# Hybrid layer with pooling, forget-gate attention, cross-attention and PEER experts

A Trainium2 kernel in raw Bass, and a series of changes to it. Each change is traced through the code, then its result is given.

Projection weights stream as items of CW = 512 columns, each cut into CH = 8 chunks that SP loads into the RING = 4 slots of `raw`. ACT rounds a chunk into `w_hi`, GpSimd (even chunks) and DVE (odd chunks) put the remainder into `w_lo`, and PE sums the products in one half of `acc`, which is then copied out. Counting semaphores order this ring: `raw_landed`, `hi_done`, `lo_even` and `lo_odd`, `chunk_used` and `acc_free`. PE transposes the normalized tokens through `misc`, with `tr_ready`, `tr_hi` and `tr_lo` between PE, ACT and DVE. In the last phase SP loads the PEER query weights into `praw`, DVE selects the 16 best keys, and GpSimd gathers the expert rows that DVE and PE combine.

## The inputs

The reference program's inputs, by name, type and shape:

~~~text
x: float32 [1, 256, 2048]
mem: float32 [1, 256, 2048]
mix_norm: float32 [1, 2048]
w_in: float32 [1, 2048, 4104]
b_forget: float32 [1, 8]
pool_w: float32 [1, 4, 256, 256]
pool_scale: float32 [1, 1024]
w_out: float32 [1, 2048, 2048]
xattn_norm: float32 [1, 2048]
mem_norm: float32 [1, 2048]
xattn_wq: float32 [1, 2048, 2048]
xattn_wk: float32 [1, 2048, 2048]
xattn_wv: float32 [1, 2048, 2048]
xattn_wo: float32 [1, 2048, 2048]
peer_norm: float32 [1, 2048]
peer_wq: float32 [1, 2048, 2048]
peer_sub_keys: float32 [1, 8, 2, 128, 128]
peer_u: float32 [1, 16384, 2048]
peer_v: float32 [1, 16384, 2048]
final_norm: float32 [2048]
~~~

## The kernel

This version passes the check below. Parts that the changes do not touch are left out, as marked.

~~~python
import concourse.bass as bass
from concourse import mybir
from contextlib import ExitStack
class Steps:
    def __init__(self, engine, semaphore, passed=None):
        self.engine, self.semaphore, self.passed, self.n = engine, semaphore, passed, 0
    def __call__(self, instruction, apart=False):
        instruction.then_inc(self.semaphore, 1)
        self.n, self.steps = self.n + 1, self.steps + 1
        self.engine.wait_ge(self.semaphore, self.n)
        if apart:
            self.engine.sem_inc(self.passed, 1)
    steps = 0
    def enter(self, i, per_turn):
        self.start, self.steps, self.per_turn = self.n, 0, per_turn
        self.n = i * per_turn + self.start
    def leave(self, turns):
        assert self.steps == self.per_turn, (self.steps, self.per_turn)
        self.n = self.start + turns * self.per_turn
def hybrid_layer(
    nc: bass.Bass, x, mem, mix_norm, w_in, b_forget, pool_w, pool_scale, w_out, xattn_norm, mem_norm,
    xattn_wq, xattn_wk, xattn_wv, xattn_wo, peer_norm, peer_wq, peer_sub_keys, peer_u, peer_v,
    final_norm, out,
):
    F32, F32R, BF16, U32 = mybir.dt.float32, mybir.dt.float32r, mybir.dt.bfloat16, mybir.dt.uint32
    ALU, ACT, AX = mybir.AluOpType, mybir.ActivationFunctionType, mybir.AxisListType
    P = 128
    S, D = x.shape[1], x.shape[2]
    TT = S // P
    KT = D // P
    PW = pool_scale.shape[1]
    FH = b_forget.shape[1]
    FD = (D - PW) // FH
    WINDOWS = (2, 4, 8, 16)
    GT = PW // len(WINDOWS) // P
    XH = 4
    XT = D // XH // P
    XSCALE, FSCALE = float(D // XH) ** -0.5, float(FD) ** -0.5
    PH = peer_sub_keys.shape[1]
    KEYS = peer_sub_keys.shape[3]
    TOP = 16
    EPS = 1e-6
    LOW, MASKED = -3.0e38, -1.0e30
    assert TT == 2 and FD == P and XT == 4 and KEYS == P and S == mem.shape[1]
    CW, KC = 512, 2
    CH = KT // KC
    RING = 4
    HALF = CH // 2
    CT = CW // P
    assert HALF == RING
    ITEMS = {}
# ... lines 52 to 55 left out
    LAST = at - 1
    T_IN = (PW + 2 * (D - PW)) // CW
    GROUPS = TT * PH
    def rows(w):
        return w.rearrange("o (k p) n -> p (o k) n", p=P)
    base = 16512
    KB = 1024
# ... lines 63 to 66 left out
    def put(name, shape, dt, offset=None):
        size = 4 if dt != BF16 else 2
        for n in shape[1:]:
            size *= n
        if offset is None:
            offset, small[0] = small[0], small[0] + (size + 31) // 32 * 32
        return nc.alloc_sbuf_tensor_at(name, shape, dt, offset=offset)
# ... lines 74 to 77 left out
    SLOTS = 3 * RING
# ... lines 79 to 123 left out
    NG = 4 * KT + PW // P
    gain_rows = put("gain_rows", [NG, P], F32)
    gains = put("gains", [P, NG], F32)
    G_MIX, G_MEM, G_X, G_PEER, G_POOL = 0, KT, 2 * KT, 3 * KT, 4 * KT
# ... lines 128 to 163 left out
    acts = put("acts", [P, 2, TOP], F32)
    wts = put("wts", [P, 2, TOP], F32)
    diag = put("diag", [P, 4, P], F32, at_f + 14 * KB)
    assert small[0] <= 229344, small[0]
    w_in_r, w_k_r, w_v_r, w_out_r = rows(w_in), rows(xattn_wk), rows(xattn_wv), rows(w_out)
    w_q_r, w_o_r, w_peer_r = rows(xattn_wq), rows(xattn_wo), rows(peer_wq)
    u_rows, v_rows = peer_u.rearrange("o n d -> (o n) d"), peer_v.rearrange("o n d -> (o n) d")
    with ExitStack() as ctx:
        acc = ctx.enter_context(nc.psum_tensor("acc", [P, 2, 2, CW], F32))
        misc = ctx.enter_context(nc.psum_tensor("misc", [P, 4, CW], F32))
        def sem(name):
            return ctx.enter_context(nc.semaphore(name))
        mem_landed, small_landed, pool_landed = sem("mem_landed"), sem("small_landed"), sem("pool_landed")
        sk_landed, pgain_landed, fgain_landed, out_landed = sem("sk_landed"), sem("pgain_landed"), sem("fgain_landed"), sem("out_landed")
        x_landed = [sem(f"x_landed{t}") for t in range(TT)]
        raw_landed = [sem(f"raw_landed{s}") for s in range(RING)]
        hi_done, lo_even, lo_odd, chunk_used = sem("hi_done"), sem("lo_even"), sem("lo_odd"), sem("chunk_used")
        acc_free, head_done, head_read = sem("acc_free"), sem("head_done"), sem("head_read")
        peer_landed, peer_used = [sem(f"peer_landed{s}") for s in range(SLOTS)], sem("peer_used")
        consts, gains_T, gains_ready, wf_hi_done, wf_ready = sem("consts"), sem("gains_T"), sem("gains_ready"), sem("wf_hi_done"), sem("wf_ready")
        inv_ready = sem("inv_ready")
        squares, var_ready, root_ready, rstd_ready = sem("squares"), sem("var_ready"), sem("root_ready"), sem("rstd_ready")
        normed_ready = [sem(f"normed_ready{t}") for t in range(TT)]
        tr_ready, tr_hi, tr_lo = sem("tr_ready"), sem("tr_hi"), sem("tr_lo")
        f_done, fa_ready, fl_ready, cum_ready = sem("f_done"), sem("fa_ready"), sem("fl_ready"), sem("cum_ready")
        diff_ready, poolT_done = sem("diff_ready"), sem("poolT_done")
        qk_done, qk_read, fneg_ready, fexp_done, fp_ready = sem("qk_done"), sem("qk_read"), sem("fneg_ready"), sem("fexp_done"), sem("fp_ready")
        pT_done, pT_copied, fo_done, fo_hi, fo_lo = sem("pT_done"), sem("pT_copied"), sem("fo_done"), sem("fo_hi"), sem("fo_lo")
        h_copied = sem("h_copied")
        xs_done, xneg_ready, xexp_done, xp_ready = sem("xs_done"), sem("xneg_ready"), sem("xexp_done"), sem("xp_ready")
        xpT_done, xpT_copied, xo_done, xo_hi, xo_lo = sem("xpT_done"), sem("xpT_copied"), sem("xo_done"), sem("xo_hi"), sem("xo_lo")
# ... lines 195 to 205 left out
        def wait_apart(engine, semaphore, value):
            engine.wait_ge(semaphore, value)
            engine.sem_inc(passed, 1)
        HW = CW // 2
        WKC = KC * CW // HW
        FIRST = ITEMS["peer"][0]
        def head_chunk(slot, kt, col, width):
            at = kt * HW + col
            return slot[:, at // CW, at % CW:at % CW + width]
        def xo_bank(u):
            return acc[:, 1, u % 2, :] if u % 4 < 2 else misc[:, u % 4, :]
        PAIRS = KT // 2
        PAIR0 = {"x": 0, "mem": PAIRS, "h1": 2 * PAIRS, "h2": 3 * PAIRS}
        BY_DVE = [2, 5, 8, 11, 12, 13, 14, 15]
        BY_PE = [k for k in range(TOP) if k not in BY_DVE]
        PC = CH * ITEMS["peer"][1]
        AHEAD = 12
        def score_batch(b):
            return (b * HW, HW) if b < 2 else ((b - 1) * CW, CW)
        @block.sync
        def _(sp):
            def item(n, w, i, first=False, chunks=range(CH)):
                for j in chunks:
                    if not (first and j < RING):
                        sp.wait_ge((lo_even, lo_odd)[j % 2], n * HALF + (j // 2 - 1))
                    sp.dma_start(raw[:, j % RING, :, :],
                                 w[:, j * KC:(j + 1) * KC, bass.ts(i, CW)]).then_inc(raw_landed[j % RING], 16)
            for t in range(TT):
                sp.dma_start(h[:, t, :], x[0, t * P:(t + 1) * P, :]).then_inc(x_landed[t], 16)
            n0, _ = ITEMS["in"]
            item(n0, w_in_r, 0, first=True, chunks=range(1))
            for v, r in ((mix_norm, G_MIX), (mem_norm, G_MEM), (xattn_norm, G_X), (peer_norm, G_PEER), (pool_scale, G_POOL)):
                v2 = v.rearrange("o (k p) -> (o k) p", p=P)
                sp.dma_start(gain_rows[r:r + v2.shape[0], :], v2).then_inc(small_landed, 16)
            sp.dma_start(bf[:, :], b_forget.rearrange("o f -> f o")).then_inc(small_landed, 16)
            sp.dma_start(wf[:, :, :], w_in_r[:, :, PW + 3 * FH * P:]).then_inc(small_landed, 16)
            item(n0, w_in_r, 0, first=True, chunks=range(1, CH))
            sp.dma_start(poolw[:, :, :, :], pool_w[0].rearrange("g (c p) d -> p g c d", p=P)).then_inc(pool_landed, 16)
            sp.wait_ge(tr_ready, PAIRS)
            sp.dma_start(normed[:, :, :], mem[0].rearrange("(t p) d -> p t d", p=P)).then_inc(mem_landed, 16)
            with sp.Fori(1, ITEMS["in"][1]) as i:
                item(i, w_in_r, i)
            for name, w in (("k", w_k_r), ("v", w_v_r), ("out", w_out_r), ("q", w_q_r)):
                n0, items = ITEMS[name]
                with sp.Fori(0, items) as i:
                    item(i + n0, w, i)
            n0, items = ITEMS["o"]
            item(n0, w_o_r, 0, chunks=range(HALF))
            sp.wait_ge(xpT_done, XH)
            sp.dma_start(skraw[:, :, :], peer_sub_keys[0].rearrange("h c k d -> k (h c) d")).then_inc(sk_landed, 16)
            item(n0, w_o_r, 0, chunks=range(HALF, CH))
            sp.wait_ge(xo_done, 2 * XH)
            sp.dma_start(peer_gain[:, :], peer_norm[0:1, :].to_broadcast([P, D])).then_inc(pgain_landed, 16)
            with sp.Fori(1, items) as i:
                item(i + n0, w_o_r, i)
            n0, items = ITEMS["peer"]
            for c in range(PC):
                i, j, u = c // CH, c % CH, c % SLOTS
                if c < RING:
                    sp.wait_ge((lo_even, lo_odd)[u % 2], n0 * HALF + (u // 2 - 1))
                elif c < SLOTS:
                    sp.wait_ge(chunk_used, n0 * CH - HALF + (u % RING + 1))
                else:
                    sp.wait_ge(peer_used, c - SLOTS + 1)
                if i == 0:
                    kt = j % HALF * WKC
                    sp.dma_start(praw[:, u, :, :].rearrange("p k (a c) -> p (k a) c", c=HW),
                                 w_peer_r[:, kt:kt + WKC, j // HALF * HW:(j // HALF + 1) * HW]).then_inc(peer_landed[u], 16)
                else:
                    sp.dma_start(praw[:, u, :, :], w_peer_r[:, j * KC:(j + 1) * KC, i * CW:(i + 1) * CW]).then_inc(peer_landed[u], 16)
            sp.wait_ge(scores_ready, items)
            sp.dma_start(final_gain[:, :], final_norm.rearrange("(o d) -> o d", o=1).to_broadcast([P, D])).then_inc(fgain_landed, 16)
            for c in range(TT):
                for half in range(2):
                    sp.wait_ge((y_scaled, y_ready)[half], c + 1)
                    cols = slice(half * D // 2, (half + 1) * D // 2)
                    sp.dma_start(out[0, c * P:(c + 1) * P, cols], y_out[:, c, cols]).then_inc(out_landed, 16)
            sp.wait_ge(out_landed, 16 * 2 * TT)
        @block.gpsimd
        def _(pool):
# ... lines 286 to 289 left out
            def low_parts(n, half, chunks=None):
                for j in chunks or range(half * HALF, half * HALF + HALF, 2):
                    pool.wait_ge(hi_done, n * CH + (j + 1))
                    nc.gpsimd.tensor_tensor(w_lo[:, j % RING, :, :], raw[:, j % RING, :, :],
                                            w_hi[:, j % RING, :, :].bitcast(F32), ALU.subtract).then_inc(lo_even, 1)
            low_parts(0, 0)
            low_parts(0, 1)
# ... lines 297 to 316 left out
            def gather_u(p, q, k, fresh=False):
                if not (fresh and k < 4):
                    wait_apart(pool, dot_done, p * TOP + (k - 3))
                nc.gpsimd.indirect_dma_start(
                    out=u_ring[:, k % 4, :], out_offset=None, in_=u_rows,
                    in_offset=bass.IndirectOffsetOnAxis(ap=idx_u[:, q, k:k + 1], axis=0)).then_inc(u_landed[k % 4], 16)
            def gather_v(g, q, k, fresh=False):
                if not (fresh and k < 4):
                    wait_apart(pool, v_used, g * TOP + (k - 3))
                nc.gpsimd.indirect_dma_start(
                    out=v_ring[:, k % 4, :], out_offset=None, in_=v_rows,
                    in_offset=bass.IndirectOffsetOnAxis(ap=idx_v[:, q, k:k + 1], axis=0)).then_inc(v_landed[k % 4], 16)
            def period(p, q):
                pool.wait_ge(routed, p + 1)
                pool.wait_ge(idx_v_ready, p)
                for k in range(TOP):
                    gather_u(p, q, k)
                    gather_v(p - 1, 1 - q, k)
# ... lines 335 to 351 left out
            for k in range(TOP):
# ... lines 353 to 358 left out
                nc.gpsimd.indirect_dma_start(
                    out=v_ring[:, k % 4, :], out_offset=None, in_=v_rows,
                    in_offset=bass.IndirectOffsetOnAxis(ap=idx_v[:, 1, k:k + 1], axis=0)).then_inc(v_landed[k % 4], 16)
        @block.scalar
        def _(act):
            def high_parts(n, half, first=False, chunks=None):
                for j in chunks or range(half * HALF, half * HALF + HALF):
                    act.wait_ge(raw_landed[j % RING], n * (2 * 16) + 16 * (j // RING + 1))
                    if not first:
                        act.wait_ge(chunk_used, n * CH + (j - RING + 1))
                    nc.scalar.activation(w_hi[:, j % RING, :, :], raw[:, j % RING, :, :], ACT.Copy).then_inc(hi_done, 1)
            def square_sums(src, i, before, fresh=False):
                for t in range(TT):
                    if not fresh:
                        act.wait_ge(squares, before * TT + (t - 1))
                    nc.scalar.activation(junk[:, t, :], src(t), ACT.Square, accum_out=sq[:, t, bass.ds(i, 1)]).then_inc(squares, 1)
            def root(k):
                act.wait_ge(var_ready, k)
                nc.scalar.activation(rt[:, :], ss[:, :], ACT.Sqrt).then_inc(root_ready, 1)
            def pair_hi(pair, bank, hi, kt, gain):
                act.wait_ge(tr_ready, pair + 1)
                for kk in range(2):
                    ins = nc.scalar.activation(hi[:, bass.ds(kt + kk, 1), :], misc[:, bank, kk * S:(kk + 1) * S], ACT.Copy,
                                               scale=gains[:, bass.ds(kt + (gain + kk), 1)])
                ins.then_inc(tr_hi, 1)
            act.wait_ge(zero_ready, 1)
            nc.scalar.activation(rt[:, 0:1], warm[:, :], ACT.Sqrt).then_inc(table_ready, 1)
            act.wait_ge(x_landed[0], 16)
            nc.scalar.activation(normed[:, 0, :], h[:, 0, :], ACT.Square, accum_out=ss[:, 0:1]).then_inc(x_squared, 1)
            act.wait_ge(x_landed[1], 16)
            nc.scalar.activation(normed[:, 1, D // 2:], h[:, 1, D // 2:], ACT.Square, accum_out=sq[:, 1, 1:2]).then_inc(x_squared, 1)
            act.wait_ge(table_ready, 1)
            root(1)
            act.wait_ge(rstd_ready, 1)
            nc.scalar.activation(normed[:, 1, 0:D // 2], h[:, 1, 0:D // 2], ACT.Copy, scale=rstd[:, 1:2]).then_inc(normed_ready[1], 1)
            high_parts(0, 0, first=True, chunks=range(1))
            act.wait_ge(gains_ready, 1)
            for p in range(PAIRS):
                pair_hi(PAIR0["x"] + p, p % 4, t1_hi, 2 * p, G_MIX)
                if p == 0:
                    nc.scalar.activation(normed[:, 1, D // 2:], h[:, 1, D // 2:], ACT.Copy, scale=rstd[:, 1:2]).then_inc(normed_ready[1], 1)
                if p < 3:
                    high_parts(0, 0, first=True, chunks=(p + 1,))
                if p == 5:
                    high_parts(0, 1, chunks=(HALF,))
            high_parts(0, 1, chunks=range(HALF + 1, CH))
            high_parts(1, 0)
            act.wait_ge(small_landed, 16 * 7)
            act.wait_ge(zero_ready, 3)
            nc.scalar.activation(wf_hi[:, :, 0:FH], wf[:, :, :], ACT.Copy).then_inc(wf_hi_done, 1)
            with act.Fori(1, T_IN) as n:
                high_parts(n, 1)
                high_parts(n + 1, 0)
            act.wait_ge(fa_ready, 1)
            nc.scalar.activation(fe[:, :], fa[:, :], ACT.Exp, scale=-1.0).then_inc(act_step, 1)
            act.wait_ge(act_step, 1)
            nc.scalar.activation(fe[:, :], fe[:, :], ACT.Ln, bias=1.0).then_inc(fl_ready, 1)
            act.wait_ge(mem_landed, 16)
            for i in range(4):
                square_sums(lambda t: normed[:, t, i * CW:(i + 1) * CW], i, i, fresh=i == 0)
                high_parts(T_IN, 1, chunks=(HALF + i,))
            root(2)
            high_parts(T_IN + 1, 0)
            act.wait_ge(rstd_ready, 2)
            nc.scalar.activation(normed[:, 1, :], normed[:, 1, :], ACT.Copy, scale=rstd[:, 1:2]).then_inc(normed_ready[1], 1)
            high_parts(T_IN + 1, 1)
            high_parts(T_IN + 2, 0)
            for g in range(len(WINDOWS)):
                act.wait_ge(poolT_done, g + 1)
                for dt in range(GT):
                    col = G_POOL + g * GT + dt
                    ins = nc.scalar.activation(t1_hi[:, g * GT + dt, :], misc[:, g, dt * S:(dt + 1) * S], ACT.Copy,
                                               scale=gains[:, col:col + 1])
                ins.then_inc(tr_hi, 1)
            for p in range(PAIRS):
                act.wait_ge(tr_ready, PAIR0["mem"] + p + 1)
                for kk in range(2):
                    ins = nc.scalar.activation(t2_hi[:, 2 * p + kk, :], misc[:, p % 4, kk * S:(kk + 1) * S], ACT.Copy,
# ... lines 437 to 452 left out
            def fox_hi(f):
                act.wait_ge(fo_done, f + 1)
                nc.scalar.activation(t1_hi[:, PW // P + f, :], misc[:, 2 + f % 2, 0:S], ACT.Copy).then_inc(fo_hi, 1)
            for j in range(CH):
                high_parts(n0 + 3 + (j + HALF) // CH, 1 - j // HALF, chunks=((j + HALF) % CH,))
# ... lines 458 to 464 left out
            def turn_hi(pair0, i, hi, gain):
                for p in range(2):
                    pair_hi(pair0 + 2 * i + p, 2 * (i % 2) + p, hi, 4 * i + 2 * p, gain)
            def residual_items(name, hi, gain, pair0, squares0):
                n0, items = ITEMS[name]
                for i in range(items):
# ... lines 471 to 475 left out
                    act.wait_ge(acc_free, n0 + i + 3)
                    nc.scalar.activation(h[:, :, i * CW:(i + 1) * CW], hs[:, i % 2, :, :], ACT.Copy).then_inc(h_copied, 1)
                    square_sums(lambda t: hs[:, i % 2, t, :], i, i + squares0)
            def x_exps(i):
                q = i % 2
                for t in range(TT):
                    act.wait_ge(xneg_ready, i * TT + t + 1)
                    nc.scalar.activation(xp[:, i, t, :], misc[:, 2 * q + t, 0:S], ACT.Exp, bias=xneg[:, q, t:t + 1],
                                         scale=xfac[:, t:t + 1], accum_out=xsum[:, q, t:t + 1]).then_inc(xexp_done, 1)
# ... lines 485 to 495 left out
            for u in range(2 * XH):
                act.wait_ge(xo_done, u + 1)
                nc.scalar.activation(t1_hi[:, 2 * u:2 * u + 2, :], xo_bank(u).rearrange("p (a s) -> p a s", a=2),
                                     ACT.Copy).then_inc(xo_hi, 1)
            residual_items("o", t2f, G_PEER, PAIR0["h2"], 8)
            n0, items = ITEMS["peer"]
            turn_hi(PAIR0["h2"], ITEMS["o"][1] - 1, t2f, G_PEER)
            root(4)
            def gate_exp(g):
                act.wait_ge(nbest_ready, g + 1)
                nc.scalar.activation(exps[:, :], best[:, :], ACT.Exp, bias=neg_best[:, 0:1],
                                     accum_out=exp_sum[:, 0:1]).then_inc(gexp_done, 1)
            def diagonals(g, q, ks=range(TOP), fresh=False):
                act.wait_ge(wts_ready, g + 1)
                for k in ks:
                    if not fresh:
                        act.wait_ge(v_used, g * TOP + (k - 3))
                    nc.scalar.activation(diag[:, k % 4, :], ident[:, :], ACT.Copy, scale=wts[:, q, k:k + 1]).then_inc(diag_ready, 1)
            def gelu(g, q, c):
                act.wait_ge(dot_done, g * TOP + TOP)
                nc.scalar.activation(acts[:, q, :], dots[:, q, :], ACT.Gelu, scale=rstd[:, c:c + 1]).then_inc(gelu_done, 1)
            def period(p, q, c, second=False, last=False):
                if second:
                    diagonals(p - 1, 1 - q, range(4), fresh=True)
                if not last:
                    gate_exp(p + 1)
                diagonals(p - 1, 1 - q, range(4 if second else 0, TOP))
                gelu(p, q, c)
            def finish(c):
# ... lines 525 to 532 left out
                act.wait_ge(y_rstd, c + 1)
                nc.scalar.activation(y_out[:, c, 0:D // 2], y_out[:, c, 0:D // 2], ACT.Copy, scale=rstd[:, c:c + 1]).then_inc(y_scaled, 1)
            def evacuate_queries(i):
                act.wait_ge(peer_used, i * CH + CH)
                if i >= 2:
                    act.wait_ge(ps_done, TT * i)
                if i == 0:
                    nc.scalar.activation(pq[:, 0, CT // 2:, :], acc[:, 1, 0, :].rearrange("p (c s) -> p c s", s=S), ACT.Copy).then_inc(acc_free, 1)
                    return
                nc.scalar.activation(pq[:, i % 2, :, :], acc[:, (i + 1) % 2, :, :].rearrange("p b (c s) -> p (b c) s", s=S),
                                     ACT.Copy).then_inc(acc_free, 1)
            def peer_scores(b):
                at, width = score_batch(b)
                act.wait_ge(rstd_ready, 4)
                for t in range(TT):
                    act.wait_ge(ps_done, b * TT + t + 1)
                    ins = nc.scalar.activation(scores[:, t, at:at + width], misc[:, 2 * (b % 2) + t, 0:width], ACT.Copy, scale=rstd[:, t:t + 1])
                ins.then_inc(scores_ready, 1)
            act.wait_ge(peer_used, HALF)
            nc.scalar.activation(pq[:, 0, 0:2, P:S], acc[:, 0, 1, 0:2 * P].rearrange("p (c s) -> p c s", s=P), ACT.Copy).then_inc(head_read, 1)
            act.wait_ge(rstd_ready, 4)
            act.wait_ge(ps_done, 2)
            at, width = score_batch(0)
            nc.scalar.activation(scores[:, 1, at:at + width], misc[:, 1, 0:width], ACT.Copy, scale=rstd[:, 1:2]).then_inc(second_scores, 1)
            gate_exp(0)
            evacuate_queries(0)
            peer_scores(1)
            evacuate_queries(1)
            peer_scores(2)
            gate_exp(1)
            evacuate_queries(2)
            peer_scores(3)
# ... lines 565 to 577 left out
            for m, k in enumerate(BY_PE):
                act.wait_ge(v_used, (GROUPS - 1) * TOP + m - 3)
                nc.scalar.activation(diag[:, m % 4, :], ident[:, :], ACT.Copy, scale=wts[:, 1, k:k + 1]).then_inc(diag_ready, 1)
            finish(1)
        @block.vector
        def _(dve):
            step = Steps(dve, dve_step, passed=passed)
            def low_parts(n, half, chunks=None):
                for j in chunks or range(half * HALF + 1, half * HALF + HALF, 2):
                    dve.wait_ge(hi_done, n * CH + (j + 1))
                    nc.vector.tensor_tensor(w_lo[:, j % RING, :, :], raw[:, j % RING, :, :],
                                            w_hi[:, j % RING, :, :].bitcast(F32), ALU.subtract).then_inc(lo_odd, 1)
            def reciprocal_root(k, sums):
                if sums is not None:
                    dve.wait_ge(squares, sums)
                    step(nc.vector.tensor_reduce(ss[:, :], sq[:, :, :], AX.X, ALU.add))
                nc.vector.tensor_scalar(ss[:, :], ss[:, :], 1.0 / D, EPS, ALU.mult, ALU.add).then_inc(var_ready, 1)
                dve.wait_ge(root_ready, k)
                nc.vector.reciprocal(rstd[:, :], rt[:, :]).then_inc(rstd_ready, 1)
                dve.wait_ge(rstd_ready, k)
            def pair_lo(done, count, bank, hi, lo, kt, gain):
                dve.wait_ge(done, count)
                for kk in range(2):
                    ins = nc.vector.scalar_tensor_tensor(
                        lo[:, bass.ds(kt + kk, 1), :], misc[:, bank:bank + 1, kk * S:(kk + 1) * S],
                        gains[:, bass.ds(kt + (gain + kk), 1)], hi[:, bass.ds(kt + kk, 1), :].bitcast(F32),
                        ALU.mult, ALU.subtract)
                ins.then_inc(tr_lo, 1)
            def evacuate(n, q, dst):
                dve.wait_ge(chunk_used, n * CH + CH)
                nc.vector.tensor_copy(dst, acc[:, q, :, :]).then_inc(acc_free, 1)
            def transposed(q):
                return acc[:, q, :, :].rearrange("p b (c s) -> p (b c) s", s=S)
            def evacuate_T(n, q, dst):
                dve.wait_ge(chunk_used, n * CH + CH)
                nc.vector.tensor_copy(dst, transposed(q)).then_inc(acc_free, 1)
            dve.wait_ge(consts, 1)
            dve.sem_inc(acc_free, 2)
            nc.vector.memset(warm[:, :], 0.0).then_inc(zero_ready, 1)
            nc.vector.memset(wf_hi[:, :, :].bitcast(F32), 0.0).then_inc(zero_ready, 1)
            nc.vector.memset(wf_lo[:, :, :].bitcast(F32), 0.0).then_inc(zero_ready, 1)
            dve.wait_ge(x_landed[1], 16)
            step(nc.vector.tensor_tensor_reduce(out=normed[:, 1, 0:D // 2], in0=h[:, 1, 0:D // 2], in1=h[:, 1, 0:D // 2], scale=1.0, scalar=0.0,
# ... lines 621 to 624 left out
            for half in range(2):
                cols = slice(half * D // 2, (half + 1) * D // 2)
                nc.vector.tensor_scalar(normed[:, 0, cols], h[:, 0, cols], rstd[:, 0:1], None, ALU.mult).then_inc(normed_ready[0], 1)
            dve.wait_ge(gains_T, 1)
            nc.vector.tensor_copy(gains[:, :], misc[:, 3, 0:NG]).then_inc(gains_ready, 1)
            dve.wait_ge(gains_ready, 1)
            for p in range(PAIRS):
                pair_lo(tr_hi, PAIR0["x"] + p + 1, p % 4, t1_hi, t1_lo, 2 * p, G_MIX)
                if p in (0, 2):
                    low_parts(0, 0, chunks=(p + 1,))
            low_parts(0, 1)
            low_parts(1, 0, chunks=(1,))
            evacuate_T(0, 0, foxT[:, 0:CT, :])
            low_parts(1, 0, chunks=(3,))
            dve.wait_ge(wf_hi_done, 1)
            dve.wait_ge(zero_ready, 3)
            nc.vector.tensor_tensor(wf_lo[:, :, 0:FH], wf[:, :, :], wf_hi[:, :, 0:FH].bitcast(F32), ALU.subtract).then_inc(wf_ready, 1)
            low_parts(1, 1)
            dve.wait_ge(inv_ready, 1)
            step(nc.vector.reciprocal(inv[:, 0:2, :], inv[:, 0:2, :]))
            low_parts(2, 0, chunks=(1,))
            evacuate_T(1, 1, foxT[:, CT:2 * CT, :])
            low_parts(2, 0, chunks=(3,))
            step(nc.vector.reciprocal(inv[:, 2:4, :], inv[:, 2:4, :]))
            with dve.Fori(1, T_IN // 2) as b:
                for q in range(2):
                    n = b * 2 + q
                    low_parts(n, 1)
                    low_parts(n + 1, 0, chunks=(1,))
                    evacuate_T(n, q, foxT[:, bass.ds(n * CT, CT), :])
                    low_parts(n + 1, 0, chunks=(3,))
            dve.wait_ge(f_done, 1)
            step(nc.vector.tensor_scalar(fz[:, :], misc[0:FH, 0, 0:S], bf[:, 0:1], None, ALU.add))
            nc.vector.scalar_tensor_tensor(fa[:, :], fz[:, :], -1.0, fz[:, :], ALU.mult, ALU.max).then_inc(fa_ready, 1)
            dve.wait_ge(fa_ready, 1)
            step(nc.vector.tensor_scalar(fz[:, :], fz[:, :], 0.0, None, ALU.min))
            def window_diff(g):
                src = foxT[:, g * GT:(g + 1) * GT, :]
                a, b = winA, winB
                step(nc.vector.tensor_copy(a[:, :, pad:], src))
                w = 1
                while w < WINDOWS[g]:
                    step(nc.vector.tensor_tensor(b[:, :, pad:], a[:, :, pad:], a[:, :, pad - w:pad - w + S], ALU.add))
                    a, b, w = b, a, 2 * w
                row = inv[:, g:g + 1, :].to_broadcast([P, GT, S])
                step(nc.vector.tensor_tensor(b[:, :, pad:], a[:, :, pad:], row, ALU.mult))
                nc.vector.tensor_tensor(diff[:, g * GT:(g + 1) * GT, :], b[:, :, pad:], src, ALU.subtract).then_inc(diff_ready, 1)
                dve.wait_ge(diff_ready, len(done_diffs) + 1)
                done_diffs.append(g)
# ... lines 674 to 680 left out
            reciprocal_root(2, 4 * TT)
            nc.vector.tensor_scalar(normed[:, 0, :], normed[:, 0, :], rstd[:, 0:1], None, ALU.mult).then_inc(normed_ready[0], 1)
            low_parts(T_IN + 1, 0, chunks=(1,))
            evacuate(T_IN, 0, foxv[:, :, 0:CW])
# ... lines 685 to 690 left out
            step(nc.vector.tensor_copy(cum_hi[:, :], cum[:, :]))
            nc.vector.tensor_tensor(cum_lo[:, :], cum[:, :], cum_hi[:, :].bitcast(F32), ALU.subtract).then_inc(cum_ready, 1)
            nc.vector.tensor_copy(sel_r[:, :, :], sel[:, :, :]).then_inc(cum_ready, 1)
            low_parts(T_IN + 1, 1)
# ... lines 695 to 720 left out
            def key_items(b):
                for q in range(2):
                    i = b * 2 + q
                    low_parts(i + n0, 1)
                    low_parts(i + (n0 + 1), 0, chunks=(1,))
                    evacuate_T(i + n0, q, memk[:, bass.ds(i * CT, CT), :])
                    low_parts(i + (n0 + 1), 0, chunks=(3,))
# ... lines 728 to 740 left out
            def fox_low(f):
                kt = PW // P + f
                dve.wait_ge(fo_hi, f + 1)
                nc.vector.tensor_tensor(t1_lo[:, kt, :], misc[:, 2 + f % 2, 0:S], t1_hi[:, kt, :].bitcast(F32), ALU.subtract).then_inc(fo_lo, 1)
            n = n0 + 3
            for j in range(CH):
# ... lines 747 to 765 left out
            def turn_lo(pair0, i, hi, lo, gain):
                for p in range(2):
                    pair_lo(tr_hi, pair0 + 4 + 2 * i + p + 1, 2 * (i % 2) + p, hi, lo, 4 * i + 2 * p, gain)
# ... lines 769 to 790 left out
            def x_max(i):
                q = i % 2
                for t in range(TT):
                    dve.wait_ge(xs_done, i * TT + t + 1)
                    step(nc.vector.tensor_reduce(xmax[:, q, t:t + 1], misc[:, 2 * q + t, 0:S], AX.X, ALU.max))
                    nc.vector.tensor_scalar(xneg[:, q, t:t + 1], xmax[:, q, t:t + 1], xfac[:, t:t + 1], -1.0,
                                            ALU.mult, ALU.mult).then_inc(xneg_ready, 1)
            def x_norm(i):
                q = i % 2
                for t in range(TT):
                    dve.wait_ge(xexp_done, i * TT + t + 1)
                    step(nc.vector.reciprocal(xrec[:, q, t:t + 1], xsum[:, q, t:t + 1]))
                    nc.vector.tensor_scalar(xp[:, i, t, :], xp[:, i, t, :], xrec[:, q, t:t + 1], None,
                                            ALU.mult).then_inc(xp_ready, 1)
# ... lines 805 to 818 left out
            def x_turned(hd):
                dve.wait_ge(xpT_done, hd + 1)
                nc.vector.tensor_copy(xpT[:, hd % 2, :, :], misc[:, hd % 2, :].rearrange("p (m s) -> p m s", m=TT)).then_inc(xpT_copied, 1)
            def xo_low(u):
                dve.wait_ge(xo_hi, u + 1)
                nc.vector.tensor_tensor(t1_lo[:, 2 * u:2 * u + 2, :], xo_bank(u).rearrange("p (a s) -> p a s", a=2),
                                        t1_hi[:, 2 * u:2 * u + 2, :].bitcast(F32), ALU.subtract).then_inc(xo_lo, 1)
            x_turned(0)
            x_max(XH - 1)
            x_turned(1)
            x_norm(XH - 1)
            for hd in range(2, XH):
                xo_low(2 * hd - 4)
                xo_low(2 * hd - 3)
                x_turned(hd)
            for u in range(2 * XH - 4, 2 * XH):
                xo_low(u)
            residual_items("o", t2_hi, t2_lo, G_PEER, PAIR0["h2"])
            n0, items = ITEMS["peer"]
            reciprocal_root(4, 3 * 4 * TT)
            dve.wait_ge(head_done, 1)
            nc.vector.tensor_copy(pq[:, 0, 0:2, 0:P], acc[:, 0, 0, 0:2 * P].rearrange("p (c s) -> p c s", s=P)).then_inc(head_read, 1)
            at, width = score_batch(0)
            dve.wait_ge(ps_done, 1)
            nc.vector.tensor_scalar(scores[:, 0, at:at + width], misc[:, 0, 0:width], rstd[:, 0:1], None, ALU.mult).then_inc(first_scores, 1)
            dve.wait_ge(first_scores, 1)
            def top16(rows):
                def each(op, apart):
                    for row in rows[:-1]:
                        op(*row)
                    step(op(*rows[-1]), apart=apart)
                each(lambda values, left, maxima, places: nc.vector.max(maxima[:, 0:8], values), True)
                for values, left, maxima, places in rows:
                    nc.vector.max_index(places[:, 0:8], maxima[:, 0:8], values)
# ... lines 853 to 873 left out
            def gates(g, q):
                dve.wait_ge(gexp_done, g + 1)
                step(nc.vector.reciprocal(exp_rec[:, :], exp_sum[:, :]))
                step(nc.vector.tensor_scalar(gate[:, q, :], exps[:, :], exp_rec[:, 0:1], None, ALU.mult))
            ROUTE_STEPS = 1 + 4 + 1 + 4 + 4 + 2
            def weights(g, q, fresh=False):
                dve.wait_ge(gelu_done, g + 1)
                if not fresh:
                    dve.wait_ge(diag_ready, g * TOP - (TOP - 1))
                nc.vector.tensor_tensor(wts[:, q, :], acts[:, q, :], gate[:, q, :], ALU.mult).then_inc(wts_ready, 1)
            def dot_products(g, q, c, ks, first=False):
                for k in ks:
                    dve.wait_ge(u_landed[k % 4], g * (16 * TOP // 4) + 16 * (k // 4 + 1))
                    if not (first and k == 0):
                        dve.wait_ge(dot_done, g * TOP + k)
                    nc.vector.tensor_tensor_reduce(out=product[:, :], in0=u_ring[:, k % 4, :], in1=hn[:, c, :], scale=1.0, scalar=0.0,
                                                   op0=ALU.mult, op1=ALU.add, accum_out=dots[:, q, k:k + 1]).then_inc(dot_done, 1)
# ... lines 891 to 926 left out
            def two_periods(b, c, next_c, last=False):
                head = b * 2 - c * PH
                period(b * 2, 0, c, c, head + 1)
                period(b * 2 + 1, 1, c, next_c, (head + 2) if next_c == c else 0, last=last)
# ... lines 931 to 951 left out
            HB = PH // 2
# ... lines 953 to 976 left out
        def _(pe):
            def chunk_ready(n, j):
                pe.wait_ge((lo_even, lo_odd)[j % 2], n * HALF + (j // 2 + 1))
            def products(n, q, hi, lo, turned, between={}, ready=None):
                pe.wait_ge(acc_free, n + 1)
                for j in range(CH):
# ... lines 983 to 986 left out
                    for kk in range(KC):
# ... lines 988 to 996 left out
                        else:
                            for t in range(TT):
                                o = acc[:, q, t, :]
                                xh, xl = (a[:, kt, t * P:(t + 1) * P] for a in (hi, lo))
                                nc.tensor.matmul(o, xh, w_hi[:, s, kk, :], start=first, stop=False)
                                nc.tensor.matmul(o, xh, w_lo[:, s, kk, :], start=False, stop=False)
                                ins = nc.tensor.matmul(o, xl, w_hi[:, s, kk, :], start=False, stop=last)
                    ins.then_inc(chunk_used, 1)
                    if j in between:
                        between[j]()
            def transposes(pair, bank, src, free=None, count=0):
                if free is not None:
                    pe.wait_ge(free, count)
                for kk in range(2):
                    for t in range(TT):
                        ins = nc.tensor.transpose(misc[:, bank, kk * S + t * P:kk * S + (t + 1) * P], src(t, kk), ident[:, :])
                ins.then_inc(tr_ready, 1)
            pe.wait_ge(consts, 1)
            pe.wait_ge(small_landed, 16 * 7)
            nc.tensor.transpose(misc[:, 3, 0:NG], gain_rows[:, :], ident[0:NG, 0:NG]).then_inc(gains_T, 1)
            pe.wait_ge(normed_ready[0], 1)
            pe.wait_ge(normed_ready[1], 1)
            pe.wait_ge(gains_ready, 1)
            def normed_pair(p, wait0=None):
                if p == 4:
                    for t in range(TT):
                        pe.wait_ge(normed_ready[t], 2)
                transposes(p, p % 4, lambda t, kk: normed[:, t, (2 * p + kk) * P:(2 * p + kk + 1) * P],
                           None if wait0 is None else tr_lo, (wait0 or 0) + p)
            for p in range(4):
                normed_pair(p)
# ... lines 1028 to 1030 left out
            with pe.Fori(1, T_IN // 2) as b:
                for q in range(2):
                    products(b * 2 + q, q, t1_hi, t1_lo, True)
            pe.wait_ge(wf_ready, 1)
            o = misc[:, 0, 0:S]
            for kt in range(KT):
# ... lines 1037 to 1055 left out
            pe.wait_ge(diff_ready, len(WINDOWS))
            pe.wait_ge(pool_landed, 16)
            for g in range(len(WINDOWS)):
                for dt in range(GT):
# ... lines 1060 to 1097 left out
            def turn(name, pair0, i):
                pe.wait_ge(acc_free, ITEMS[name][0] + i + 3)
                for p in range(2):
                    transposes(None, 2 * (i % 2) + p, lambda t, kk: hs[:, i % 2, t, (2 * p + kk) * P:(2 * p + kk + 1) * P],
                               tr_hi if name == "o" else tr_lo, pair0 + 4 + 2 * i + p - 3)
            def sub_keys():
                pe.wait_ge(sk_landed, 16)
                pe.wait_ge(xo_lo, 2 * XH)
                for p in range(4):
                    for a in range(4):
                        ins = nc.tensor.transpose(misc[:, p, a * P:(a + 1) * P], skraw[:, 4 * p + a, :], ident[:, :])
                    ins.then_inc(skT_done, 1)
            def residual_items(name, hi, lo, pair0, ready=None, first={}):
                n0, items = ITEMS[name]
                for i in range(items):
                    products(n0 + i, i % 2, hi, lo, False, ready=None if i else ready,
                             between={HALF - 1: lambda: turn(name, pair0, i - 1)} if i else first)
# ... lines 1115 to 1161 left out
            def p_scores(b, ts=range(TT)):
# ... lines 1163 to 1172 left out
                for t in ts:
                    if b == 0:
                        pe.wait_ge(head_read, t + 1)
                    for c in cs:
                        at = (c - cs[0]) * KEYS
# ... lines 1178 to 1180 left out
            def head_chunks(bank, half, j, cols):
                u, width = half * HALF + j, cols.stop - cols.start
                for kk in range(WKC):
                    kt = j * WKC + kk
                    for ct in range(2):
                        ins = nc.tensor.matmul(bank[:, ct * width:(ct + 1) * width], head_chunk(praw[:, u], kk, ct * P, P),
                                               t2f[:, kt, cols], start=kt == 0 and ct == 0,
                                               stop=kt == KT - 1 and ct == 1, skip_group_check=True)
                return ins
# ... lines 1190 to 1210 left out
            def query_item(i, between):
                q = (i + 1) % 2
                if i == 1:
                    pe.wait_ge(head_read, 2)
                else:
                    pe.wait_ge(acc_free, n0 + i + 1)
# ... lines 1217 to 1255 left out
_INS = ['x', 'mem', 'mix_norm', 'w_in', 'b_forget', 'pool_w', 'pool_scale', 'w_out', 'xattn_norm', 'mem_norm', 'xattn_wq',
        'xattn_wk', 'xattn_wv', 'xattn_wo', 'peer_norm', 'peer_wq', 'peer_sub_keys', 'peer_u', 'peer_v', 'final_norm']
_OUTS = [((1, 256, 2048), 'float32')]
def kernel(**inputs):
# ... lines 1260 to 1265 left out
    for name in _INS:
        a = _np.ascontiguousarray(inputs[name])
        arrays[f"in_{name}_dram"] = a
        args.append(nc.dram_tensor(f"in_{name}_dram", a.shape, _mybir.dt.from_np(a.dtype), kind="ExternalInput").ap())
    for i, (shape, dtype) in enumerate(_OUTS):
        dt = _mybir.dt.from_np(_np.dtype(dtype))
        args.append(nc.dram_tensor(f"out_{i}_dram", shape, dt, kind="ExternalOutput").ap())
# ... lines 1273 to 1276 left out
~~~

## The check

Each version is built for the chip and then run in the instruction-level simulator with its race detector on. The run must end, and the outputs must be finite and agree with the reference within bounds. A version can fail by a data race (a PSUM bank conflict among them), a semaphore race, a deadlock, NaN or inf, wrong values, a read of memory that it has not written, or a refusal by the build. The simulator fills memory that was never written with NaN and refuses most reads of bytes that still belong to an earlier tile.

## Change 1, to the kernel above

~~~diff
--- before.py
+++ after.py
@@ -837,7 +837,7 @@
             n0, items = ITEMS["peer"]
             reciprocal_root(4, 3 * 4 * TT)
             dve.wait_ge(head_done, 1)
-            nc.vector.tensor_copy(pq[:, 0, 0:2, 0:P], acc[:, 0, 0, 0:2 * P].rearrange("p (c s) -> p c s", s=P)).then_inc(head_read, 1)
+            nc.vector.tensor_copy(pq[:, 0, 0:2, 0:P], acc[:, 0, 0, :].rearrange("p (c s) -> p c s", s=S)[:, :, 0:P]).then_inc(head_read, 1)
             at, width = score_batch(0)
             dve.wait_ge(ps_done, 1)
             nc.vector.tensor_scalar(scores[:, 0, at:at + width], misc[:, 0, 0:width], rstd[:, 0:1], None, ALU.mult).then_inc(first_scores, 1)
~~~

The DVE copy that fills `pq[:, 0, 0:2, 0:P]` now reads two blocks of P columns spaced S apart in `acc[:, 0, 0, :]`, where it read the first 2 * P columns contiguously. Two things are to be checked: whether the columns read are those where `head_chunks` puts the two column tiles, and whether `head_done` orders every write of those columns before the copy.

`head_chunks` writes column tile `ct` to `bank[:, ct * width:(ct + 1) * width]`, where `width` is the number of token columns in `cols`. The head item is split by token tile: `p_scores` waits for `head_read` at `t + 1`, and ACT takes the second tile from `acc[:, 0, 1, 0:2 * P]` in adjacent blocks of P. Each bank therefore receives P = 128 tokens, and in `acc[:, 0, 0, :]` the column tiles lie in columns 0 to 127 and 128 to 255. The new view steps by S = 256 and reads columns 0 to 127 and 256 to 383.

`dve.wait_ge(head_done, 1)` still precedes the copy, and query item 1, which reuses this half of `acc`, waits for `head_read` at 2. The order is kept, but no `head_chunks` matmul of this bank writes columns 256 to 383. They hold sums of an earlier `products` call, which writes all CW columns; a start flag clears written-bits and leaves data.

`pq[:, 0, 1, 0:P]` thus takes old projection sums. The first head's scores for tokens 0 to 127 are finite but wrong, other experts are picked, and those output rows are wrong.

Verdict: it gives wrong values.

Result: the version gave wrong values.

~~~text
output 0 (1, 256, 2048): relative error 1.322e-01 (under 2e-2 is asked for); farthest at (0, 87, 1876): 1.3113211393356323 for -0.7949181199073792
~~~

## Change 2, to the kernel above

~~~diff
--- before.py
+++ after.py
@@ -1012,7 +1012,7 @@
                         ins = nc.tensor.transpose(misc[:, bank, kk * S + t * P:kk * S + (t + 1) * P], src(t, kk), ident[:, :])
                 ins.then_inc(tr_ready, 1)
             pe.wait_ge(consts, 1)
-            pe.wait_ge(small_landed, 16 * 7)
+            pe.wait_ge(small_landed, 16 * 5)
             nc.tensor.transpose(misc[:, 3, 0:NG], gain_rows[:, :], ident[0:NG, 0:NG]).then_inc(gains_T, 1)
             pe.wait_ge(normed_ready[0], 1)
             pe.wait_ge(normed_ready[1], 1)
~~~

The PE's wait before transposing `gain_rows` is lowered from 16 * 7 to 16 * 5 on `small_landed`, which seven DMAs still increment. Two things are to be checked: whether `small_landed` at 16 * 5 implies that all five loads into `gain_rows` have landed, and whether every reader of `bf` and `wf` is still ordered after their loads.

Seven loads raise `small_landed` by 16 each: five into `gain_rows`, then `bf`, then `wf`, 112 in all, and `sp` issues them with no wait between. The Trainium skill, page "DMA: Bandwidth & Descriptors", states that a load's increments come from engines that finish independently, and that a later transfer's early increments can fill a shared count. One engine gives at most 7 of the 112, so the count can reach 105 while that engine's share of `gain_rows` is missing. Every increment of `bf` or `wf` inside the first 80 leaves one of the gain loads' 80 still owed. Before `nc.tensor.transpose(misc[:, 3, 0:NG], gain_rows[:, :], ident[0:NG, 0:NG])` PE waits only for `consts` and this count, so different sets of loads can release it.

ACT reads `wf` after `act.wait_ge(small_landed, 16 * 7)`, the full total. DVE reads `wf` after `wf_hi_done`, and `bf` later in the same program. Those readers are ordered.

The fault is PE's wait at 80: a semaphore race, after which the transpose may read rows of `gain_rows` that were never written.

Verdict: it fails with a semaphore race.

Result: the version failed with a semaphore race.

~~~text
SemaphoreRace: PE (I-5118) waits for semaphore $101 small_landed >= 80, which can be met by SP (I-149) (incremented it to 16), SP (I-150) (incremented it to 32), SP (I-151) (incremented it to 48), SP (I-152) (incremented it to 64), SP (I-153) (incremented it to 80) and also by SP (I-151) (incremented it to 48), SP (I-152) (incremented it to 64), SP (I-153) (incremented it to 80), SP (I-154) (incremented it to 96), SP (I-155) (incremented it to 112): on hardware the wait may pass after either.
~~~

## Change 3, to the kernel above

~~~diff
--- before.py
+++ after.py
@@ -646,13 +646,16 @@
             evacuate_T(1, 1, foxT[:, CT:2 * CT, :])
             low_parts(2, 0, chunks=(3,))
             step(nc.vector.reciprocal(inv[:, 2:4, :], inv[:, 2:4, :]))
-            with dve.Fori(1, T_IN // 2) as b:
-                for q in range(2):
-                    n = b * 2 + q
-                    low_parts(n, 1)
-                    low_parts(n + 1, 0, chunks=(1,))
-                    evacuate_T(n, q, foxT[:, bass.ds(n * CT, CT), :])
-                    low_parts(n + 1, 0, chunks=(3,))
+            assert T_IN == 6
+            for n in range(2, T_IN):
+                low_parts(n, 1)
+                low_parts(n + 1, 0, chunks=(1,))
+                evacuate_T(n, n % 2, foxT[:, n * CT:(n + 1) * CT, :])
+                low_parts(n + 1, 0, chunks=(3,))
+                if n == 3:
+                    dve.wait_ge(wf_hi_done, 1)
+                    dve.wait_ge(zero_ready, 3)
+                    nc.vector.tensor_tensor(wf_lo[:, :, 0:FH], wf[:, :, :], wf_hi[:, :, 0:FH].bitcast(F32), ALU.subtract).then_inc(wf_ready, 1)
             dve.wait_ge(f_done, 1)
             step(nc.vector.tensor_scalar(fz[:, :], misc[0:FH, 0, 0:S], bf[:, 0:1], None, ALU.add))
             nc.vector.scalar_tensor_tensor(fa[:, :], fz[:, :], -1.0, fz[:, :], ALU.mult, ALU.max).then_inc(fa_ready, 1)
~~~

The DVE's `Fori` over the later "in" items becomes a Python loop, and a second subtraction into `wf_lo`, with a second `wf_ready` increment, follows item 3. Two things are to be checked: whether the PE's reads of `wf_lo`, after its wait for `wf_ready` at 1, are ordered after both writes, and whether the unrolled turns keep the loop's wait counts and `acc` halves.

PE runs `pe.wait_ge(wf_ready, 1)` after its pair loop, whose last call is item 5. DVE raises `wf_ready` twice from one FIFO queue, so a count of 1 is always the first subtraction. The second stands before `low_parts(4, 1)`, which makes odd chunks 5 and 7 of item 4. PE's gate `chunk_ready` asks for `lo_odd` at 4 * 4 + 3 = 19 for chunk 5 of that item, and a DVE instruction behind the second write makes that increment on completion. PE has thus passed both writes before it reads `wf_lo`. `wf` and `wf_hi` are the same for both, and the repeated waits, `wf_hi_done` at 1 and `zero_ready` at 3, were already met.

GT blocks of S = 256 must fit a 512-column bank of `misc`, so PW is 512 or 1024; the pair loop covers every item only for an even T_IN, so PW is 1024 and T_IN is 6. `Fori(1, 3)` gave `b * 2 + q` = 2 to 5, as `range(2, T_IN)` does. `n % 2` equals `q`, the slice `n * CT` to `(n + 1) * CT` is the same, and the `hi_done` and `chunk_used` counts use the same `n`.

Verdict: it passes the check.

Result: the version passed the check.

## Change 4, on top of change 3

~~~diff
--- before.py
+++ after.py
@@ -173,7 +173,7 @@
         misc = ctx.enter_context(nc.psum_tensor("misc", [P, 4, CW], F32))
         def sem(name):
             return ctx.enter_context(nc.semaphore(name))
-        mem_landed, small_landed, pool_landed = sem("mem_landed"), sem("small_landed"), sem("pool_landed")
+        mem_landed, small_landed, pool_landed, gate_landed = sem("mem_landed"), sem("small_landed"), sem("pool_landed"), sem("gate_landed")
         sk_landed, pgain_landed, fgain_landed, out_landed = sem("sk_landed"), sem("pgain_landed"), sem("fgain_landed"), sem("out_landed")
         x_landed = [sem(f"x_landed{t}") for t in range(TT)]
         raw_landed = [sem(f"raw_landed{s}") for s in range(RING)]
@@ -237,13 +237,17 @@
             for v, r in ((mix_norm, G_MIX), (mem_norm, G_MEM), (xattn_norm, G_X), (peer_norm, G_PEER), (pool_scale, G_POOL)):
                 v2 = v.rearrange("o (k p) -> (o k) p", p=P)
                 sp.dma_start(gain_rows[r:r + v2.shape[0], :], v2).then_inc(small_landed, 16)
-            sp.dma_start(bf[:, :], b_forget.rearrange("o f -> f o")).then_inc(small_landed, 16)
-            sp.dma_start(wf[:, :, :], w_in_r[:, :, PW + 3 * FH * P:]).then_inc(small_landed, 16)
             item(n0, w_in_r, 0, first=True, chunks=range(1, CH))
+            item(1, w_in_r, 1)
+            sp.dma_start(wf[:, :, :], w_in_r[:, :, PW + 3 * FH * P:]).then_inc(gate_landed, 16)
+            sp.dma_start(bf[:, :], b_forget.rearrange("o f -> f o")).then_inc(gate_landed, 16)
+            item(2, w_in_r, 2)
             sp.dma_start(poolw[:, :, :, :], pool_w[0].rearrange("g (c p) d -> p g c d", p=P)).then_inc(pool_landed, 16)
+            item(3, w_in_r, 3)
             sp.wait_ge(tr_ready, PAIRS)
-            sp.dma_start(normed[:, :, :], mem[0].rearrange("(t p) d -> p t d", p=P)).then_inc(mem_landed, 16)
-            with sp.Fori(1, ITEMS["in"][1]) as i:
+            for t in range(TT):
+                sp.dma_start(normed[:, t, :], mem[0, t * P:(t + 1) * P, :]).then_inc(mem_landed, 16)
+            with sp.Fori(4, ITEMS["in"][1]) as i:
                 item(i, w_in_r, i)
             for name, w in (("k", w_k_r), ("v", w_v_r), ("out", w_out_r), ("q", w_q_r)):
                 n0, items = ITEMS[name]
@@ -403,17 +407,20 @@
                     high_parts(0, 1, chunks=(HALF,))
             high_parts(0, 1, chunks=range(HALF + 1, CH))
             high_parts(1, 0)
-            act.wait_ge(small_landed, 16 * 7)
+            with act.Fori(1, 4) as n:
+                high_parts(n, 1)
+                high_parts(n + 1, 0)
+            act.wait_ge(gate_landed, 16 * 2)
             act.wait_ge(zero_ready, 3)
             nc.scalar.activation(wf_hi[:, :, 0:FH], wf[:, :, :], ACT.Copy).then_inc(wf_hi_done, 1)
-            with act.Fori(1, T_IN) as n:
+            with act.Fori(4, T_IN) as n:
                 high_parts(n, 1)
                 high_parts(n + 1, 0)
             act.wait_ge(fa_ready, 1)
             nc.scalar.activation(fe[:, :], fa[:, :], ACT.Exp, scale=-1.0).then_inc(act_step, 1)
             act.wait_ge(act_step, 1)
             nc.scalar.activation(fe[:, :], fe[:, :], ACT.Ln, bias=1.0).then_inc(fl_ready, 1)
-            act.wait_ge(mem_landed, 16)
+            act.wait_ge(mem_landed, 16 * TT)
             for i in range(4):
                 square_sums(lambda t: normed[:, t, i * CW:(i + 1) * CW], i, i, fresh=i == 0)
                 high_parts(T_IN, 1, chunks=(HALF + i,))
@@ -636,9 +643,6 @@
             low_parts(1, 0, chunks=(1,))
             evacuate_T(0, 0, foxT[:, 0:CT, :])
             low_parts(1, 0, chunks=(3,))
-            dve.wait_ge(wf_hi_done, 1)
-            dve.wait_ge(zero_ready, 3)
-            nc.vector.tensor_tensor(wf_lo[:, :, 0:FH], wf[:, :, :], wf_hi[:, :, 0:FH].bitcast(F32), ALU.subtract).then_inc(wf_ready, 1)
             low_parts(1, 1)
             dve.wait_ge(inv_ready, 1)
             step(nc.vector.reciprocal(inv[:, 0:2, :], inv[:, 0:2, :]))
@@ -1015,7 +1019,7 @@
                         ins = nc.tensor.transpose(misc[:, bank, kk * S + t * P:kk * S + (t + 1) * P], src(t, kk), ident[:, :])
                 ins.then_inc(tr_ready, 1)
             pe.wait_ge(consts, 1)
-            pe.wait_ge(small_landed, 16 * 7)
+            pe.wait_ge(small_landed, 16 * 5)
             nc.tensor.transpose(misc[:, 3, 0:NG], gain_rows[:, :], ident[0:NG, 0:NG]).then_inc(gains_T, 1)
             pe.wait_ge(normed_ready[0], 1)
             pe.wait_ge(normed_ready[1], 1)
~~~

The `wf` and `bf` loads move later onto `gate_landed`, items 1 to 3 are issued before the `mem` load, that load is split in two, and the earlier `wf_lo` subtraction goes. Two things are to be checked: whether every reader of `wf` and `bf` is ordered after both `gate_landed` transfers, and whether the new order on `sp` lets every engine's waits be met.

`gate_landed` receives 16 from `wf` and 16 from `bf`, and ACT waits for `16 * 2`, the total, before it reads `wf` into `wf_hi`. DVE reads `wf` for `wf_lo` behind `wf_hi_done` at 1, and `bf` further down the same program, so both stand behind ACT's wait. `small_landed` keeps five loads, and PE's `16 * 5` asks for all of them.

On `sp`, items 1 to 3 wait only for `lo_even` and `lo_odd`; the last chunk of item 3 asks for 3 * 4 + 2 = 14. Those parts need x, the gains, the weights and DVE's unchanged waits for `consts` and `inv_ready`, not `mem`, `wf` or `bf`. `tr_ready` reaches PAIRS = 8 from the x transposes.

ACT reaches `wf_hi` after `high_parts(4, 0)`. Its chunk 3 needs `lo_odd` at 16, which DVE's `low_parts(3, 1)` completes, and `chunk_used` at 32. PE's item 3 needs `acc_free` at 4, that is 2 plus the evacuations of items 0 and 1. DVE waits for `wf_hi_done` only after all of these. The two `mem` loads give 32 = 16 * TT, so every wait is met.

Verdict: it passes the check.

Result: the version passed the check.

## Change 5, to the kernel above

~~~diff
--- before.py
+++ after.py
@@ -549,7 +549,7 @@
                     ins = nc.scalar.activation(scores[:, t, at:at + width], misc[:, 2 * (b % 2) + t, 0:width], ACT.Copy, scale=rstd[:, t:t + 1])
                 ins.then_inc(scores_ready, 1)
             act.wait_ge(peer_used, HALF)
-            nc.scalar.activation(pq[:, 0, 0:2, P:S], acc[:, 0, 1, 0:2 * P].rearrange("p (c s) -> p c s", s=P), ACT.Copy).then_inc(head_read, 1)
+            nc.scalar.activation(pq[:, 0, 0:2, P:S], acc[:, 0, 0, :].rearrange("p (c s) -> p c s", s=S)[:, :, P:S], ACT.Copy).then_inc(head_read, 1)
             act.wait_ge(rstd_ready, 4)
             act.wait_ge(ps_done, 2)
             at, width = score_batch(0)
~~~

The ACT copy that fills `pq[:, 0, 0:2, P:S]` now reads columns P:S of each S-wide block in `acc[:, 0, 0, :]`, in place of the first 2 * P columns of `acc[:, 0, 1, :]`. Two things are to be checked: whether those columns hold the second token tile's finished products once `peer_used` reaches `HALF`, and whether ACT's read stays apart from other engines' accesses to that bank.

`head_chunks` puts column tile `ct` at `ct * width`, and the head products lie by token tile in two banks. DVE takes tokens 0 to 127 from `acc[:, 0, 0, 0:2 * P]` in adjacent blocks of P; the replaced ACT line took tokens 128 to 255 from `acc[:, 0, 1, 0:2 * P]` in the same layout. `peer_used` at HALF = 4 covers four chunks of WKC = 4, all KT = 16. The new view reads columns 128 to 255 and 384 to 511 of the first bank. The former are column tile 1 of tokens 0 to 127 and go to `pq[:, 0, 0, P:S]`: wrong tile, wrong tokens. The latter are untouched by the head matmuls and hold an earlier item's sums.

ACT's read stands behind `peer_used`, DVE's read of the same bank behind `head_done`; the PE lines that could order the two are left out. The Trainium skill, page "PSUM — Partial Sum Buffer", states that two such reads at once raise a collision error. Provided the two are ordered, the wrong columns decide the result: they are read in every run.

The first head's queries for tokens 128 to 255 are wrong, so wrong experts are picked and those output rows are wrong.

Verdict: it gives wrong values.

Result: the version gave wrong values.

~~~text
output 0 (1, 256, 2048): relative error 1.401e-01 (under 2e-2 is asked for); farthest at (0, 204, 1486): -0.340996116399765 for 2.3862557411193848
~~~

## Change 6, on top of change 4

~~~diff
--- before.py
+++ after.py
@@ -420,7 +420,7 @@
             nc.scalar.activation(fe[:, :], fa[:, :], ACT.Exp, scale=-1.0).then_inc(act_step, 1)
             act.wait_ge(act_step, 1)
             nc.scalar.activation(fe[:, :], fe[:, :], ACT.Ln, bias=1.0).then_inc(fl_ready, 1)
-            act.wait_ge(mem_landed, 16 * TT)
+            act.wait_ge(mem_landed, 16)
             for i in range(4):
                 square_sums(lambda t: normed[:, t, i * CW:(i + 1) * CW], i, i, fresh=i == 0)
                 high_parts(T_IN, 1, chunks=(HALF + i,))
~~~

ACT's wait before the square sums over `normed` is lowered from 16 * TT to 16 on `mem_landed`, which the two per-tile `mem` loads both increment. Two things are to be checked: whether `mem_landed` at 16 implies that the rows each `square_sums` call reads have landed, and whether the later in-place scalings of `normed` by ACT and DVE are ordered after both loads.

The two `mem` loads add 16 each, so 16 alone would name neither tile. `sp` issues both before `Fori(4, ITEMS["in"][1])`, and ACT runs `high_parts(4, 0)` before this wait. That call asks for `raw_landed[0]` at 4 * 32 + 16 = 144, the ninth load of slot 0, issued after both `mem` loads. A slot is reloaded only after its low part is made, so 144 includes all 16 increments of that ninth load.

The `mem` loads and the chunk load have 128 as outermost size on both sides, so each uses all 16 engines of the one SP row. The Trainium skill, page "DMA: Bandwidth & Descriptors", states that an engine consumes its ring in order and that its increment lands only after every earlier write from that engine. Both tiles have landed and `mem_landed` is 32 when ACT arrives, so every `square_sums` call reads finished rows.

DVE scales `normed[:, 0, :]` after `squares` reaches 4 * TT = 8, all from ACT instructions behind that point. ACT scales `normed[:, 1, :]` after `rstd_ready` at 2, which follows the same count. Both scalings come after both loads.

Verdict: it passes the check.

Result: the version passed the check.
